# A change to a kernel

A Trainium2 kernel in raw Bass for eight cores. Each change is traced through the code before it is run; then its result is given, and at the end why.

## The inputs

From the reference program:

~~~python
D_MODEL = 1024
BATCH = 1
SEQ = 512
DEPTH = 1
CHUNK = 64
MIX_W = D_MODEL
GLA_HEADS = 4
GLA_DV = MIX_W // 2 // GLA_HEADS
GLA_DK = GLA_DV // 2
GLA_QK_W = GLA_HEADS * GLA_DK
GLA_V_W = GLA_HEADS * GLA_DV
GLA_RANK = 16
GLA_GATE_NORM = 16.0
ATT_HEADS = 8
ATT_DH = (MIX_W - GLA_V_W) // ATT_HEADS
ATT_W = ATT_HEADS * ATT_DH
BAND_CHUNKS = 8
BAND = (BAND_CHUNKS + 1) * CHUNK
REL_CLIP = 128
PEER_HEADS = 8
N_KEYS = 128
N_EXPERTS = N_KEYS * N_KEYS
PEER_DK = 256
PEER_TOPK = 16
PEER_BLOCK = 128
PLE_DIM = 256
RMS_EPS = 1e-6
SPLIT_SIZES = (GLA_QK_W, GLA_QK_W, GLA_V_W, GLA_RANK, GLA_V_W, ATT_W, ATT_W, ATT_W)
SPLIT_POINTS = tuple(int(v) for v in np.cumsum(SPLIT_SIZES)[:-1])
IN_W = sum(SPLIT_SIZES)
kernel_name = 'hybrid_gla_bandattn_peer_ple'
_drawn_inputs = setup_inputs
def setup_inputs(seed: int = 0) -> dict:
    key = jax.random.key(seed)
    ks = jax.random.split(key, 20)
    nrm = jax.random.normal
    D = D_MODEL
    return {
        'x': nrm(ks[0], (BATCH, SEQ, D), jnp.float32),
        'p': nrm(ks[1], (DEPTH, BATCH, SEQ, PLE_DIM), jnp.float32),
        'norm_mix': 1.0 + 0.02 * nrm(ks[2], (DEPTH, D), jnp.float32),
        'w_in': nrm(ks[3], (DEPTH, D, IN_W), jnp.float32) * D ** -0.5,
        'gla_gate_w2': nrm(ks[4], (DEPTH, GLA_RANK, GLA_QK_W), jnp.float32) * GLA_RANK ** -0.5,
        'gla_gate_b': 0.1 * nrm(ks[5], (DEPTH, GLA_QK_W), jnp.float32),
        'gla_head_norm': 1.0 + 0.02 * nrm(ks[6], (DEPTH, GLA_DV), jnp.float32),
        'rel_bias': 0.1 * nrm(ks[7], (DEPTH, ATT_HEADS, 2 * REL_CLIP + 1), jnp.float32),
        'w_out': nrm(ks[8], (DEPTH, MIX_W, D), jnp.float32) * MIX_W ** -0.5,
        'norm_ffn': 1.0 + 0.02 * nrm(ks[9], (DEPTH, D), jnp.float32),
        'peer_wq': nrm(ks[10], (DEPTH, D, PEER_HEADS * PEER_DK), jnp.float32) * D ** -0.5,
        'peer_subkeys': nrm(ks[11], (DEPTH, PEER_HEADS, 2, N_KEYS, PEER_DK // 2), jnp.float32) * (PEER_DK // 2) ** -0.5,
        'peer_u': nrm(ks[12], (DEPTH, N_EXPERTS, D), jnp.float32) * D ** -0.5,
        'peer_v': nrm(ks[13], (DEPTH, N_EXPERTS, D), jnp.float32) * PEER_HEADS ** -0.5,
        'norm_ple': 1.0 + 0.02 * nrm(ks[14], (DEPTH, D), jnp.float32),
        'w_ple_gate': nrm(ks[15], (DEPTH, D, D), jnp.float32) * D ** -0.5,
        'w_ple': nrm(ks[16], (DEPTH, PLE_DIM, D), jnp.float32) * PLE_DIM ** -0.5,
        'final_norm': 1.0 + 0.02 * nrm(ks[17], (D,), jnp.float32),
    }
def setup_inputs(seed=0):
    import zlib
    import numpy as np
    out = dict(_drawn_inputs(seed))
    spreads = {}
    factors = {'gla_head_norm': 3.385,
     'rel_bias': 4.03,
     'norm_ple': 193.778,
     'final_norm': 23.755,
     'norm_ffn': 3.591}
    for name, (base, spread) in spreads.items():
        noise = np.random.default_rng([zlib.crc32(name.encode()), seed]).standard_normal(out[name].shape)
        drawn = base * np.exp(spread * noise) if base else spread * noise
        out[name] = __import__('jax').numpy.asarray(drawn.astype(out[name].dtype))
    for name, factor in factors.items():
        out[name] = (out[name] * factor).astype(out[name].dtype)
    return out
~~~

## The kernel

This version passes the check below. Parts that the changes do not touch are left out, as marked.

~~~python
import numpy as np
import concourse.bass as bass
from concourse import mybir
F32 = mybir.dt.float32
F32R = mybir.dt.float32r
I32 = mybir.dt.int32
U32 = mybir.dt.uint32
ALU = mybir.AluOpType
ACT = mybir.ActivationFunctionType
AX = mybir.AxisListType
P = 128
CORES = 8
SEQ, D = 512, 1024
NT, ND = SEQ // P, D // P
CHUNK = 64
OWN = SEQ - CHUNK
GLA_HEADS, GLA_DK, GLA_DV, RANK = 4, 64, 128, 16
QK_W, V_W = GLA_HEADS * GLA_DK, GLA_HEADS * GLA_DV
NP = GLA_HEADS // 2
ATT_HEADS, ATT_DH = 8, 64
# ... lines 21 to 29 left out
PH, NKEYS, TOPK, DK = 8, 128, 16, 128
N_EXPERTS = NKEYS * NKEYS
ROUNDS = PH // 2
PAIRS = ROUNDS * TOPK
PLE = 256
KE = PLE // P
# ... lines 36 to 38 left out
UC = 256
U_GK, U_GQ, U_AK, U_AQ, U_GV, U_OG, U_AV = 0, 1, (2, 4), (3, 5), 6, 8, 10
U_OUT, U_WQ, U_GATE = 12, 16, 24
N_UNITS = 28
RAW, SPLIT = 4, 3
LAST = N_UNITS - 1
BY_POOL = (3, 7, 9)
LENT, BY_SEQ = 14, range(U_WQ, U_WQ + 2)
BY_PARTS = U_WQ
WHOLE = range(U_WQ + 2, U_GATE)
MADE = (*range(15), 16, 15, 17, *range(U_GATE, N_UNITS))
# ... lines 50 to 58 stand in the diff
        self.banks = banks
        self.full = [nc.alloc_semaphore(f"bank_full{b}") for b in range(len(banks))]
        self.free = [nc.alloc_semaphore(f"bank_free{b}") for b in range(len(banks))]
        self.jobs, self.uses, self.next = {}, [0] * len(banks), 0
    def plan(self, names, ring):
        for name in names:
            b = self.next % ring
            self.jobs[name] = (b, self.uses[b])
            self.uses[b] += 1
            self.next = b + 1
    def all_read(self, b):
        return self.free[b], self.uses[b]
    def at(self, name):
        return self.banks[self.jobs[name][0]]
    def is_free(self, name):
        b, n = self.jobs[name]
        return self.free[b], n
    def is_full(self, name):
        b, n = self.jobs[name]
        return self.full[b], n + 1
    def was_read(self, name):
        b, n = self.jobs[name]
        return self.free[b], n + 1
    def made(self, name):
        return self.full[self.jobs[name][0]], 1
    def read(self, name):
        return self.free[self.jobs[name][0]], 1
class Chain:
    def __init__(self, eng, sem):
        self.eng, self.sem, self.n = eng, sem, 0
# ... lines 89 to 93 left out
def build(nc, ins, out):
    sem = nc.alloc_semaphore
# ... lines 96 to 98 left out
    cursor = [base]
    def room(kib):
        at = cursor[0]
# ... lines 102 to 104 left out
    def at(name, shape, offset, dt=F32):
        return nc.alloc_sbuf_tensor_at(name, shape, dt, offset=offset)
    def own(name, shape, dt=F32):
        n = 4
        for s in shape[1:]:
            n *= s
        return at(name, shape, room((n + 31) // 32 * 32 / 1024), dt)
    KB = 1024
    a = room(48)
    XH, XL = at("xg_t_high", [P, ND, SEQ], a, F32R), at("xg_t_low", [P, ND, SEQ], a + 16 * KB, F32R)
    XT, VG, VA = at("x_t", [P, ND, SEQ], a + 32 * KB), \
# ... lines 116 to 122 stand in the diff
    KG, XF = at("gla_k_t", [P, NP, SEQ], b + 8 * KB), at("xf", [P, D], b + 8 * KB)
    OT = at("out_t", [P, ND, CHUNK], b + 8 * KB)
# ... lines 125 to 127 left out
    HF, HG = at("h_final_t", [P, ND, CHUNK], b + 16 * KB), at("h_final_gained_t", [P, ND, CHUNK], b + 18 * KB)
# ... lines 129 to 131 left out
    mask = at("valid", [P, SEQ], c + 8 * KB)
    GLR = at("glr_t", [P, SEQ], c + 10 * KB)
# ... lines 134 to 143 stand in the diff
    wl = [own(f"w_low{j}", [P, ND, UC], F32R) for j in range(SPLIT)]
    wh.append(at("w_high_lent", [P, ND, UC], b + 8 * KB, F32R))
# ... lines 146 to 152 left out
    ident, dup, ones = own("ident", [P, P]), own("dup", [P, P]), own("ones", [P, SEQ])
    causal = own("causal", [P, CHUNK], I32)
    eps = own("eps", [P, 1])
    raw_last, gain_t = own("w_raw_last", [P, ND, UC]), own("gains_t", [P, 4 * ND])
    x2_at = cursor[0]
    X2 = own("own_split", [P, ND, 2 * CHUNK], F32R)
# ... lines 159 to 164 left out
    MT = own("mixed_t", [P, ND, CHUNK])
    parted_at = cursor[0]
# ... lines 167 to 174 stand in the diff
    QH = at("att_q_high", [P, HP, P], rm_at, F32R)
    RM, w2 = own("gla_rms", [P, QK_W]), own("gate_w2", [P, QK_W])
    assert cursor[0] >= mixed_end
    HT = own("h_gained_t", [P, ND, CHUNK])
# ... lines 179 to 181 left out
    R2 = [own("halves01", [P, 2 * UC]), at("halves23", [P, 2 * UC], silu_at)]
    R = [R2[j // 2][:, j % 2 * UC:(j % 2 + 1) * UC] for j in range(4)]
# ... lines 184 to 186 left out
    w_emb = [at("w_ple0", [P, D], b + 16 * KB), own("w_ple1", [P, D])]
    p_t = own("p_t", [P, KE, CHUNK])
# ... lines 189 to 194 stand in the diff
    best, nbest = own("best", [P, ROUNDS, TOPK]), own("neg_best", [P, ROUNDS])
    pos, posf, exf = own("pos", [P, TOPK], U32), own("pos_f", [P, TOPK]), own("expert_f", [P, TOPK])
    expert, last_parts = own("expert", [P, PAIRS], U32), own("last_expert_parts", [P, 2 * PARTED], U32)
# ... lines 198 to 204 stand in the diff
        [("score", h) for h in range(HP)] + [("gv", 1, t) for t in range(NT)] + ["og0", "og1", "gla_o", ("av", 0, 0), "og_t"] + \
# ... lines 206 to 229 stand in the diff
    s_at0, s_mx, s_p, s_ri, s_pn = sem("gla_scores_cleared"), sem("att_max"), sem("att_exp"), sem("att_rinv_made"), \
        sem("att_normalised")
    s_sq, s_mt, s_mh, s_m2 = sem("gla_squared"), sem("gla_out_steps"), sem("mixed_high"), sem("mixed_split_made")
    s_sg, s_x2h, s_x2l = sem("out_gate_scaled"), sem("own_high"), sem("own_low")
    s_best, s_gexp, s_gate, s_idx, s_sel = sem("best_found"), sem("gate_exp_made"), sem("gate_steps"), \
        sem("experts_found"), sem("select_steps")
# ... lines 236 to 242 stand in the diff
    def low_done(n):
        mine = [k for k in MADE[:MADE.index(n) + 1] if (k in BY_POOL) == (n in BY_POOL)]
# ... lines 245 to 266 left out
    unit_last = ["gk1", "gq", "ak1", "aq0", "ak3", "aq1", ("gv", 0, NT - 1), ("gv", 1, NT - 1), "og0", "og1",
                 ("av", 0, NT - 1), ("av", 1, NT - 1)] + [f"wo{k}" for k in range(4)] + \
# ... lines 269 to 275 stand in the diff
        return k - o if o <= k < o + 6 else k % 2
    def was_folded(k):
# ... lines 278 to 280 left out
    with nc.Block() as block:
        @block.sync
        def _(sp):
            def unit(n):
                if n == BY_VALUES[0]:
                    sp.wait_ge(*ps.is_full("gla_o"))
                elif n in BY_KEYS:
                    sp.wait_ge(*ps.is_full("pv"))
                elif n == BY_MIXED[0]:
                    sp.wait_ge(*ps.is_full("wo3"))
# ... lines 291 to 297 stand in the diff
                    sp.wait_ge(*ps.was_read("og_t"))
                elif n >= RAW and n != LAST and n not in BY_SPARE:
                    sp.wait_ge(*low_done(before(n, raw_slot)))
                for d, to in raw_parts(n):
                    sp.dma_start(to.rearrange("p k n -> p (k n)"), ins["weights"][n, :, d.start * UC:d.stop * UC])\
                        .then_inc(s_raw[raw_slot(n)], 16)
# ... lines 304 to 335 left out
            for k in range(KE):
                sp.dma_start(w_emb[k][:], ins["w_ple"][:, k * D:(k + 1) * D]).then_inc(s_emb, 16)
            for n in range(U_AV, U_OUT):
                unit(n)
            for h in range(HP):
                sp.wait_ge(*ps.was_read(("score", h)))
# ... lines 342 to 349 stand in the diff
                sp.wait_ge(s_out, half + 1)
                sp.dma_start(out[:, half * SEQ // 2:(half + 1) * SEQ // 2], OT[:, mine, :].rearrange("p d t -> p (d t)"))\
                    .then_inc(s_stored, 16)
            sp.wait_ge(s_stored, 32)
        @block.gpsimd
        def _(pool):
# ... lines 356 to 372 left out
            def low(n):
                pool.wait_ge(*high_done(n))
# ... lines 375 to 385 stand in the diff
                nc.gpsimd.tensor_scalar(BIAS[:, h, 0:FAR], mask[:, 0:FAR], bias_far[:, h:h + 1], None, ALU.add)\
                    .then_inc(s_biased, 1)
                nc.gpsimd.tensor_tensor(BIAS[:, h, FAR:SEQ], BIAS[:, h, FAR:SEQ], mask[:, FAR:SEQ], ALU.add)\
# ... lines 389 to 406 stand in the diff
                    pool.wait_ge(s_val, j - RING + 1)
                if j < PAIRS - PARTED:
                    nc.gpsimd.indirect_dma_start(row[j % RING][:], None, ins["uv"], bass.IndirectOffsetOnAxis(
                        ap=expert[:, j:j + 1], axis=0)).then_inc(s_row[j % RING], 16)
# ... lines 411 to 424 left out
        def _(pe):
# ... lines 426 to 444 left out
            def halves(name, n, split, first=0, end=ND):
                if first == 0:
                    pe.wait_ge(*low_done(n))
                    pe.wait_ge(*ps.is_free(name))
                o, s = ps.at(name)[:, 0:UC], slot(n)
                for d in range(first, end):
                    mm(o, split[:, d, :], wh[s][:, d, :], start=(d == 0), stop=False)
                    last = mm(o, split[:, d, :], wl[s][:, d, :], start=False, stop=(d == ND - 1))
                if end == ND:
                    last.then_inc(*ps.made(name))
            def fold_t(name, k, part0=0, free=True):
                pe.wait_ge(*ps.was_read(parts[k]))
                if free:
                    pe.wait_ge(*ps.is_free(name))
                for i in range(2):
                    last = mm(ps.at(name)[:, (part0 + i) * CHUNK:(part0 + i + 1) * CHUNK], R[buffer(k)][:, i * P:(i + 1) * P],
                              dup[:, 0:CHUNK], start=True, stop=True)
                return last
# ... lines 463 to 560 left out
                    last = nc.tensor.transpose(ps.at(("p_t", h))[:, tok[t]], S[:, h, tok[t]], ident[:])
# ... lines 562 to 565 left out
            for h in range(HP):
                if h % 2 == 0:
                    for t in range(NT):
                        pe.wait_ge(*ps.was_read(("av", h // 2, t)))
                pe.wait_ge(*ps.was_read(("p_t", h)))
                for t in range(NT):
                    last = mm(ps.at("pv")[:, h * P:(h + 1) * P], VA[:, t, h * P:(h + 1) * P], PT[:, h, tok[t]],
# ... lines 573 to 583 stand in the diff
            halves("wo1", U_OUT + 1, M2, GLA_HEADS)
            add_t(0)
            halves("wo2", U_OUT + 2, M2, GLA_HEADS // 2)
            add_t(1)
# ... lines 588 to 593 stand in the diff
            halves(("wq", 0, 1), U_WQ + 1, X2, 0, ND // 2)
            pe.wait_ge(s_x2l, 3)
            for half in range(2):
                halves(("wq", 0, half), U_WQ + half, X2, ND // 2, ND - 2)
            pe.wait_ge(s_x2l, 4)
# ... lines 599 to 621 left out
            def query(r, half, side):
                name, n = ("q_t", r, half), U_WQ + 2 * r + half
                if side == 0:
                    pe.wait_ge(*raw_ready(n))
                    pe.wait_ge(*ps.is_free(name))
# ... lines 627 to 629 left out
                if side == 1:
# ... lines 631 to 661 stand in the diff
            for side in range(2):
                query(1, 1, side)
            for r in range(ROUNDS):
                for i in range(TOPK):
# ... lines 666 to 687 stand in the diff
                pe.wait_ge(s_hs, k + 1)
                for d in (2 * k, 2 * k + 1):
                    last = mm(ps.at("final")[:, 0:CHUNK], ones[:, 0:P], HS[:, d, :], start=(d == 0), stop=(d == ND - 1))
                if k == 3:
                    last.then_inc(*ps.made("final"))
            def fold_gate(k):
                fold_t(f"g{k}_t", 11 + k).then_inc(*ps.made(f"g{k}_t"))
            pe.wait_ge(s_x2l, 5)
# ... lines 696 to 701 stand in the diff
            fold_gate(0)
# ... lines 703 to 711 left out
        def _(act):
            A = nc.scalar.activation
# ... lines 714 to 736 left out
            def halves(name, **factor):
                k = parts.index(name)
                act.wait_ge(*ps.is_full(name))
                if before(k, buffer) is not None:
                    act.wait_ge(*was_folded(before(k, buffer)))
                A(R[buffer(k)][:], ps.at(name)[:, 0:UC], ACT.Copy, **factor).then_inc(*ps.read(name))
# ... lines 743 to 787 left out
            A(QC[:], QC[:], ACT.Exp, scale=1.0 / GATE_NORM).then_inc(s_chain_a, 1)
            high(7)
            high(8)
            def value_rows(v, half, t):
                name, to = (v, half, t), VG if v == "gv" else VA
                act.wait_ge(*ps.is_full(name))
# ... lines 794 to 800 stand in the diff
            for i in range(2):
                act.wait_ge(*ps.was_read(f"aq{i}_t"))
            A(QH[:], QBD[:], ACT.Copy).then_inc(s_kqh, 1)
# ... lines 804 to 831 left out
            act.wait_ge(*ps.is_full("pv"))
            for par in range(2):
                mine = slice(par * ATT_DH, (par + 1) * ATT_DH)
                A(M2[mine, GLA_HEADS:ND, 0:CHUNK],
# ... lines 836 to 845 stand in the diff
                act.wait_ge(*ps.was_read(f"wo{k}_t"))
                A(X2[:, 2 * k:2 * k + 2, 0:CHUNK], HT[:, 2 * k:2 * k + 2, :], ACT.Copy).then_inc(s_x2h, 1)
            def query_t(r, half):
                act.wait_ge(*ps.is_full(("q_t", r, half)))
                if r:
                    act.wait_ge(*ps.is_full(("sc", r - 1)))
# ... lines 852 to 861 left out
            for half in range(2):
                halves(("wq", 0, half))
# ... lines 864 to 873 stand in the diff
                  accum_out=gsum[:, r:r + 1]).then_inc(s_gexp, 1)
            gate_exp(0)
            act.wait_ge(*ps.is_full("value"))
            A(value[:].rearrange("p d t -> p (d t)"), ps.at("value")[:], ACT.Copy).then_inc(*ps.read("value"))
            for r in range(ROUNDS):
                for i in range(TOPK):
# ... lines 880 to 888 left out
                    for n, where in ((U_GATE, (1, 14)), (U_GATE + 1, (3, 0)), (U_GATE + 2, (3, 3)), (LAST, (3, 6))):
                        for half in range(2):
# ... lines 891 to 919 stand in the diff
        @block.vector
        def _(dve):
# ... lines 922 to 937 left out
            def invert(k):
                dve.wait_ge(s_rms, k + 1)
                V_.reciprocal(rstd[:, k:k + 1], rms[:, k:k + 1]).then_inc(s_rstd, 1)
                dve.wait_ge(s_rstd, k + 1)
# ... lines 942 to 989 left out
            V_.scalar_tensor_tensor(out=QG[:], in0=ps.at("gq_t")[:, 0:P].rearrange("p (m t) -> p m t", m=NP),
                                    scalar=GLA_DK ** -0.5, in1=RB[:, OWN:SEQ].unsqueeze(1).broadcast_to([P, NP, CHUNK]),
                                    op0=ALU.mult, op1=ALU.mult).then_inc(*ps.read("gq_t"))
# ... lines 993 to 1103 left out
            for par in range(2):
                mine = slice(par * ATT_DH, (par + 1) * ATT_DH)
                dve.wait_ge(s_mh, 2 + par)
                last = V_.tensor_tensor(M2[mine, GLA_HEADS:ND, CHUNK:2 * CHUNK],
                                        ps.at("pv")[mine, :].rearrange("p (h t) -> p h t", h=HP)
                                        [:, :, par * CHUNK:(par + 1) * CHUNK],
                                        M2[mine, GLA_HEADS:ND, 0:CHUNK].bitcast(F32), ALU.subtract)
# ... lines 1111 to 1128 stand in the diff
                if k == 1:
                    low(BY_SEQ[1])
# ... lines 1131 to 1199 left out
            def gates(r):
                dve.wait_ge(s_gexp, r + 1)
                V_.reciprocal(ginv[:, r:r + 1], gsum[:, r:r + 1]).then_inc(s_gate, 1)
                dve.wait_ge(s_gate, 2 * r + 1)
                g = gate[:, r * TOPK:(r + 1) * TOPK]
                V_.tensor_scalar(g, g, ginv[:, r:r + 1], None, ALU.mult).then_inc(s_gate, 1)
# ... lines 1206 to 1213 stand in the diff
                V_.scalar_tensor_tensor(out=u, in0=u, scalar=1.0, in1=XF[:], op0=ALU.mult, op1=ALU.mult,
                                        accum_out=acts[:, j:j + 1]).then_inc(s_dot, 1)
# ... lines 1216 to 1222 stand in the diff
            found(0, 1, 2)
            found(0, 2, FOUND)
# ... lines 1225 to 1233 stand in the diff
            for r in range(ROUNDS):
                for i in range(TOPK):
# ... lines 1236 to 1253 left out
                            gates(r + 1)
                    for n, where in ((U_GATE, (2, 2)), (U_GATE + 1, (3, 2)), (U_GATE + 2, (3, 5)), (LAST, (3, 8))):
# ... lines 1256 to 1278 stand in the diff
            dve.wait_ge(s_hg, ND)
            for half in range(2):
                mine = slice(half * ND // 2, (half + 1) * ND // 2)
                V_.tensor_tensor(OT[:, mine, :], HG[:, mine, :], final[:].unsqueeze(1).broadcast_to([P, ND // 2, CHUNK]),
                                 ALU.mult).then_inc(s_out, 1)
_SHAPES = {
# ... lines 1285 to 1291 stand in the diff
    import concourse.bacc as bacc
    from concourse.bass_utils import run_bass_kernel_spmd
    nc = bacc.Bacc("TRN2", target_bir_lowering=False, num_devices=CORES, dynamic_dma_scratch_size=4096)
    ins = {n: nc.dram_tensor(n, s, F32, kind="ExternalInput").ap() for n, s in _SHAPES.items()}
# ... lines 1296 to 1303 left out
    wq = np.asarray(peer_wq)[0].reshape(D, 2, ROUNDS, UC).transpose(0, 2, 1, 3).reshape(D, PH * UC)
# ... lines 1305 to 1311 left out
    shared = {
# ... lines 1313 to 1316 left out
        "head_norm": np.asarray(gla_head_norm)[0].reshape(P, 1),
        "bias_near": by_pair(table[:, where]),
# ... lines 1319 to 1324 stand in the diff
        "w_ple": np.ascontiguousarray(rows(np.asarray(w_ple)[0])).reshape(P, KE * D),
    }
    seq, emb = np.asarray(x)[0], np.asarray(p)[0, 0]
    in_maps = []
    for core in range(CORES):
        seen = (core + 1) * CHUNK
        pad = SEQ - seen
        own = emb[core * CHUNK:seen].T
        valid = np.zeros((1, SEQ), np.float32)
        valid[:, :pad] = NEG
        mine = np.concatenate([np.zeros((pad, D), seq.dtype), seq[:seen]])
# ... lines 1336 to 1345 left out
~~~

## The check

Each version is built for the chip and then run in the instruction-level simulator with its race detector on. The run must end, and the outputs must be finite and agree with the reference within bounds. A version can fail by a data race, a semaphore race, a deadlock, NaN or inf, wrong values, a read of memory that it has not written, or a refusal by the build. The simulator fills memory that was never written with NaN and refuses most reads of bytes that still belong to an earlier tile. The race detector takes semaphore waits and drains, with what follows from them, as order. Queue order serves between TensorE's matmuls and transposes, except in the row-tile case below; on another engine it does not order a compute instruction's write after an earlier compute instruction's read, whatever the distance. It also counts as data races, when nothing orders them, two engines on one PSUM bank and 32-partition quadrant, reads included; two matmuls from different row tiles of one tiling mode into one bank and quadrant; and two Pool instructions in which different Q7 cores both read or both write the same 16 partitions, the cores being counted from each operand's start partition. A wait on an engine's compute instruction covers its earlier compute instructions. Most reads of SBUF or PSUM bytes last written under another tensor's name are refused, padding included.

## Change 1, to the kernel above

~~~diff
--- before.py
+++ after.py
@@ -50,9 +50,9 @@
 BY_VALUES, BY_SPARE, BY_MIXED, BY_KEYS = range(U_WQ + 2, U_WQ + 3), range(U_WQ + 3, U_WQ + 4), range(U_GATE, U_GATE + 2), range(U_GATE + 2, U_GATE + 3)
 G_MIX, G_FFN, G_PLE, G_FINAL = 0, ND, 2 * ND, 3 * ND
 FOUND = TOPK // 2
-RING, DIAGS, H_ROW, VALUE_ROW = 6, 4, 3, 4
+RING, DIAGS, GAIN_ROW, VALUE_ROW = 6, 4, 5, 4
 PARTED = 2
-PSUM_RING = 6
+PSUM_RING = 7
 WARM = 4
 class Banks:
     def __init__(self, nc, banks):
@@ -116,7 +116,7 @@
         at("gla_values", [P, NT, V_W], a + 32 * KB), at("att_values", [P, NT, ATT_W], a + 40 * KB)
     KH = at("att_k_high", [P, HP, SEQ], a + 40 * KB, F32R)
     row = [at(f"expert_row{j}", [P, 2 * D], a + 8 * KB * j) for j in range(RING)]
-    H0, H = at("h_mixed", [P, D], a + 8 * KB * H_ROW), at("h", [P, D], a + 8 * KB)
+    GR, XROW = at("gain_rows", [P, D], a + 8 * KB * GAIN_ROW), at("x_own_rows", [P, D], a + 8 * KB * GAIN_ROW + 4 * KB)
     b = room(20)
     XR = [at(f"x_rows{t}", [P, D], b + (0, 4, 12, 16)[t] * KB) for t in range(NT)]
     KT, KL, PT = at("att_k_t", [P, HP, SEQ], b), at("att_k_low", [P, HP, SEQ], b, F32R), at("att_p_t", [P, HP, SEQ], b)
@@ -134,10 +134,10 @@
     w_rank, WR = at("w_rank", [P, ND, RANK], c + 12 * KB), at("w_rank_split", [P, ND, P // RANK, RANK], c, F32R)
     causal_f = at("causal_f", [P, CHUNK], c + 14 * KB)
     QT, rest = at("peer_q_t", [P, 4, CHUNK], c + 8 * KB), at("rest", [P, 2, NKEYS], c + 9 * KB)
-    diag = [at(f"diag{j}", [P, P], c + 10 * KB + j * KB // 2) for j in range(DIAGS)]
-    Z = [at(f"ple_gate{j}", [P, 2, CHUNK], c + (8 + j) * KB) for j in range(2)]
+    diag = [at(f"diag{j}", [P, CHUNK], c + 10 * KB + j * KB // 4) for j in range(DIAGS)]
+    Z = [at(f"ple_gate{j}", [P, 2, CHUNK], c + 8 * KB + j * KB // 2) for j in range(4)]
     value = at("ple_value_t", [P, ND, CHUNK], c + 12 * KB)
-    XI, HS = at("x_own_t", [P, ND, CHUNK], c + 14 * KB), at("h_final_squares_t", [P, ND, CHUNK], c + 14 * KB)
+    HS = at("h_squares_t", [P, ND, CHUNK], c + 14 * KB)
     raw_at = cursor[0]
     raw = [own(f"w_raw{j}", [P, ND, UC]) for j in range(RAW)]
     wh = [own(f"w_high{j}", [P, ND, UC], F32R) for j in range(SPLIT)]
@@ -167,8 +167,7 @@
     RB = own("rstd_rows", [P, SEQ])
     QC = own("own_sums", [P, NP, 2, CHUNK])
     QG, Q2 = own("gla_q", [P, NP, CHUNK]), own("gla_q_scaled", [P, NP, 2, CHUNK])
-    XO = own("x_own_gained_t", [P, ND, CHUNK])
-    XI_IN = at("x_own_t_in", [P, ND, CHUNK], cursor[0])
+    XI = own("x_own_t", [P, ND, CHUNK])
     QL = at("att_q_low", [P, HP, P], cursor[0], F32R)
     QBD = own("att_q_blocks", [P, HP, P])
     rm_at = cursor[0]
@@ -189,6 +188,7 @@
     nmax, rsum, rinv = own("att_nmax", [P, HP]), own("att_rsum", [P, HP]), own("att_rinv", [P, HP])
     ssq, rms, rstd = own("ssq", [P, NT + 2]), own("rms", [P, NT + 2]), own("rstd", [P, NT + 2])
     iota = own("iota", [P, NCAND])
+    ssq_half, sum_t, gate_rstd = own("own_ssq", [P, 2]), own("h_ssq_t", [P, CHUNK]), own("gate_rstd", [P, CHUNK])
     final, table_probe = own("final_rstd", [P, CHUNK]), own("table_probe", [P, 1])
     top, idx = own("top", [P, 2, TOPK]), own("top_idx", [P, 2, TOPK], U32)
     cv, cr, ce = own("cand_values", [P, NCAND]), own("cand_rest", [P, NCAND]), own("cand_experts", [P, NCAND])
@@ -198,7 +198,7 @@
     gate, gsum, ginv = own("gate", [P, PAIRS]), own("gate_sum", [P, ROUNDS]), own("gate_inv", [P, ROUNDS])
     acts, gel = own("acts", [P, PAIRS]), own("gelu", [P, PAIRS])
     bank = [nc.alloc_psum_tensor(f"bank{j}", [P, SEQ], F32) for j in range(8)]
-    acc = bank[PSUM_RING:]
+    acc = bank[PSUM_RING]
     ps = Banks(nc, bank)
     early = ["gk0", "gk1", "glr", "gq", "ak0", "rb", "ak1", "z0", "z1", "aq0", "gq_t", "ak2", "ak3", "aq1", ("gv", 0, 0),
              "aq0_t", "aq1_t"] + [("gv", 0, t) for t in range(1, NT)] + ["gla_s0", "gla_s1"] + \
@@ -206,24 +206,26 @@
         [("av", 0, 1), "gla_ssq", ("av", 0, 2), ("av", 0, 3)] + [("p_t", h) for h in range(HP)] + \
         [("av", 1, t) for t in range(NT)] + ["pv"]
     ps.plan(early, len(bank))
-    late = ["wo0", "wo1", "wo0_t", "wo2", "wo1_t", "wo3", "wo2_t", ("wq", 0, 0), ("wq", 0, 1), "wo3_t",
-            ("q_t", 0, 0), ("q_t", 0, 1), ("sc", 0), "gain0", "gain1", "value"]
+    late = ["wo0", "wo1", "wo0_t", "wo2", "wo1_t", "wo3", "wo2_t", "h0", ("wq", 0, 0), ("wq", 0, 1), "wo3_t",
+            ("q_t", 0, 0), ("q_t", 0, 1), ("sc", 0), "h1", "value"]
     for r in range(1, ROUNDS):
         late += [("q_t", r, 0), ("q_t", r, 1), ("sc", r)]
-    ps.plan(late + ["g0", "g1", "g2", "g3", "g0_t", "g1_t", "g2_t", "g3_t", "final"], PSUM_RING)
+    ps.plan(late + ["g0", "ssq", "g1", "g2", "g3", "g0_t", "g1_t", "g2_t", "g3_t", "final"], PSUM_RING)
     s_xt, s_x, s_gain, s_rank, s_small = [sem(f"x_t_loaded{d}") for d in range(ND)], \
         [sem(f"x_loaded{t}") for t in range(NT)], sem("gains_t_loaded"), sem("rank_loaded"), sem("small_loaded")
     s_raw0, s_hi0, s_lo0 = [sem(f"first_raw_loaded{i}") for i in range(3)], sem("first_high"), sem("first_low")
     s_bias, s_xi, s_keys, s_emb, s_pt_in = sem("bias_loaded"), sem("x_own_loaded"), sem("keys_loaded"), \
         sem("w_ple_loaded"), sem("p_loaded")
-    s_h0, s_h0_used = sem("h_mixed_copied"), sem("h_mixed_used")
-    s_xi_moved, s_hmade = sem("x_own_moved"), sem("h_made")
+    s_rows, s_xf = sem("own_rows_loaded"), sem("xf_made")
+    s_kept, s_hmade = sem("h_kept"), sem("h_made")
+    s_sq_t, s_sum_t, s_gate_rstd, s_z = sem("h_squared"), sem("h_ssq_made"), sem("gate_rstd_made"), sem("ple_gate_scaled")
+    s_zv = sem("ple_gate_valued")
     s_raw = [sem(f"raw_loaded{j}") for j in range(len(raw))]
     s_hi, s_gate_hi, s_lo_pool, s_lo_dve = sem("weights_high"), sem("gate_weights_high"), sem("weights_low_pool"), sem("weights_low_dve")
     s_const, s_dconst, s_biased, s_iota = sem("pool_consts"), sem("dve_consts"), sem("bias_masked"), sem("iota_made")
     s_ssq, s_rms, s_rstd, s_rd = sem("ssq_made"), sem("rms_made"), sem("rstd_made"), sem("rstd_diag_made")
-    s_xh, s_xl, s_wr, s_own, s_xo = sem("xg_t_high_made"), sem("xg_t_low_made"), sem("rank_weights_split"), \
-        sem("own_split_made"), sem("x_own_gained")
+    s_xh, s_xl, s_wr, s_own = sem("xg_t_high_made"), sem("xg_t_low_made"), sem("rank_weights_split"), \
+        sem("own_split_made")
     s_kqh, s_kql = sem("att_k_q_high"), sem("att_k_q_low")
     s_gz, s_w2 = sem("glr_split_made"), sem("gate_w2_split")
     s_chain_a, s_chain_d, s_kq = sem("gate_chain_act"), sem("gate_chain_dve"), sem("gla_k_q_scaled")
@@ -236,7 +238,6 @@
     s_row = [sem(f"expert_row_in{j}") for j in range(RING)]
     s_last_u, s_last_idx = [sem(f"last_expert_u_in{k}") for k in range(PARTED)], sem("last_expert_parts_found")
     s_dot, s_gelu, s_diag, s_val = sem("acts_made"), sem("gelu_made"), sem("diag_made"), sem("rows_added")
-    s_acc_a, s_acc_d, s_ht = sem("experts_added_act"), sem("experts_added_dve"), sem("h_transposed")
     s_gm, s_hf, s_hs, s_hg = sem("ple_gated"), sem("h_final"), sem("h_final_squared"), \
         sem("h_final_gained")
     s_table, s_final, s_out, s_stored = sem("tables_in"), sem("final_rstd_made"), sem("out_made"), sem("out_stored")
@@ -269,7 +270,7 @@
         [("wq", 0, half) for half in range(2)] + [("q_t", r, half) for r in range(1, ROUNDS) for half in range(2)] + \
         [f"g{k}" for k in range(4)]
     parts = ["gq", "aq0", "aq1", "og0", "og1"] + [u for n, u in enumerate(unit_last) if n >= U_OUT and n not in WHOLE]
-    folds = ["gq_t", "aq0_t", "aq1_t", "og_t", "og_t"] + [f"wo{k}_t" for k in range(4)] + \
+    folds = ["gq_t", "aq0_t", "aq1_t", "og_t", "og_t"] + [None] * 4 + \
         [("q_t", 0, half) for half in range(2)] + [f"g{k}_t" for k in range(4)]
     def buffer(k):
         o = parts.index("wo0")
@@ -291,7 +292,7 @@
                     sp.wait_ge(s_x2l, 4)
                 elif n == BY_MIXED[1]:
                     sp.wait_ge(s_x2l, 4)
-                    sp.wait_ge(s_xi_moved, 1)
+                    sp.wait_ge(s_kept, 1)
                     sp.wait_ge(*ps.is_full(("q_t", 0, 1)))
                 elif n == BY_PARTS:
                     sp.wait_ge(*ps.is_full("og1"))
@@ -342,8 +343,14 @@
             sp.dma_start(keys_t[:].rearrange("p u n -> p (u n)"), ins["keys_t"]).then_inc(s_keys, 16)
             for n in (*range(U_OUT, U_WQ), BY_VALUES[0], BY_PARTS):
                 unit(n)
-            sp.dma_start(XI_IN[:].rearrange("p d t -> p (d t)"), ins["x_own_t"]).then_inc(s_xi, 16)
-            for n in (U_WQ + 1, BY_SPARE[0], U_WQ + 4, U_WQ + 5, LAST, *BY_KEYS, U_WQ + 6, U_WQ + 7, *BY_MIXED):
+            sp.dma_start(XI[:].rearrange("p d t -> p (d t)"), ins["x_own_t"]).then_inc(s_xi, 16)
+            for n in (U_WQ + 1, BY_SPARE[0], U_WQ + 4, U_WQ + 5, LAST):
+                unit(n)
+            sp.wait_ge(*ps.is_full("pv"))
+            for half in range(2):
+                sp.dma_start(XROW[half * CHUNK:(half + 1) * CHUNK, :], ins["x"][OWN:SEQ, :]).then_inc(s_rows, 16)
+            sp.dma_start(GR[:], ins["gain_ffn"].broadcast_to([P, D])).then_inc(s_rows, 16)
+            for n in (*BY_KEYS, U_WQ + 6, U_WQ + 7, *BY_MIXED):
                 unit(n)
             for half in range(2):
                 mine = slice(half * ND // 2, (half + 1) * ND // 2)
@@ -375,11 +382,6 @@
                 s = slot(n)
                 nc.gpsimd.tensor_tensor(wl[s][:], raw[raw_slot(n)][:], wh[s][:].bitcast(F32), ALU.subtract)\
                     .then_inc(s_lo_pool, 1)
-            pool.wait_ge(s_gain, 16)
-            for d in range(ND):
-                pool.wait_ge(s_xt[d], 16)
-                nc.gpsimd.tensor_scalar(XO[:, d, :], XT[:, d, OWN:SEQ], gain_t[:, G_FFN + d:G_FFN + d + 1], None, ALU.mult)\
-                    .then_inc(s_xo, 1)
             low(3)
             pool.wait_ge(s_bias, 48)
             for h in range(HP):
@@ -389,18 +391,13 @@
                     .then_inc(s_biased, 1)
             low(7)
             low(9)
-            pool.wait_ge(s_xi, 16)
-            pool.wait_ge(*ps.is_full("wo2"))
-            nc.gpsimd.tensor_copy(XI[:], XI_IN[:]).then_inc(s_xi_moved, 1)
             for j in range(PAIRS):
                 if j == 0:
                     pool.wait_ge(*ps.is_full(("wq", 0, 1)))
                 if j < 3 or j % FOUND == 0:
                     pool.wait_ge(s_idx, j + 1 if j < 2 else j // FOUND * FOUND + FOUND)
-                if j == H_ROW:
-                    pool.wait_ge(s_h0_used, 1)
-                    for g in range(2):
-                        pool.wait_ge(*ps.was_read(f"gain{g}"))
+                if j == GAIN_ROW:
+                    pool.wait_ge(s_xf, 2)
                 if j == VALUE_ROW:
                     pool.wait_ge(*ps.is_full(unit_last[BY_VALUES[0]]))
                 elif j >= RING:
@@ -573,11 +570,33 @@
                               start=(t == 0), stop=(t == NT - 1))
             last.then_inc(*ps.made("pv"))
             def add_t(k):
-                fold_t(f"wo{k}_t", 5 + k).then_inc(*ps.made(f"wo{k}_t"))
+                pe.wait_ge(*ps.was_read(f"wo{k}"))
+                pe.wait_ge(*ps.is_free(f"wo{k}_t"))
+                o = ps.at(f"wo{k}_t")
+                mm(o[:, 0:P], ident[:], XI[:, 2 * k:2 * k + 2, :].rearrange("p d t -> p (d t)"), start=True, stop=False)
+                for i in range(2):
+                    last = mm(o[:, i * CHUNK:(i + 1) * CHUNK], R[buffer(5 + k)][:, i * P:(i + 1) * P], dup[:, 0:CHUNK],
+                              start=False, stop=(i == 1))
+                last.then_inc(*ps.made(f"wo{k}_t"))
+            def kept_t():
+                pe.wait_ge(*ps.all_read(PSUM_RING))
+                mm(acc[:], ident[:], XI[:].rearrange("p d t -> p (d t)"), start=True, stop=False)
+                for d in range(ND):
+                    last = mm(acc[:, d * CHUNK:(d + 1) * CHUNK], R[buffer(5 + d // 2)][:, d % 2 * P:(d % 2 + 1) * P],
+                              dup[:, 0:CHUNK], start=False, stop=False)
+                last.then_inc(s_kept, 1)
+            def own_rows(g):
+                pe.wait_ge(*ps.is_free(f"h{g}"))
+                for k in (2 * g, 2 * g + 1):
+                    pe.wait_ge(*ps.was_read(f"wo{k}"))
+                mm(ps.at(f"h{g}")[:], dup[:], R2[g][:], start=True, stop=False).then_inc(s_hmade, 1)
+                pe.wait_ge(s_rows, 48)
+                mm(ps.at(f"h{g}")[:], ident[:], XROW[:, g * SEQ:(g + 1) * SEQ], start=False, stop=True).then_inc(*ps.made(f"h{g}"))
             pe.wait_ge(s_m2, 1)
             halves("wo0", U_OUT, M2, 0, GLA_HEADS)
             halves("wo1", U_OUT + 1, M2, 0, GLA_HEADS)
             halves("wo2", U_OUT + 2, M2, 0, GLA_HEADS // 2)
+            pe.wait_ge(s_xi, 16)
             pe.wait_ge(s_m2, 2)
             pe.wait_ge(*ps.was_read("pv"))
             halves("wo0", U_OUT, M2, GLA_HEADS)
@@ -588,6 +607,7 @@
             halves("wo3", U_OUT + 3, M2, 0, ND // 2)
             add_t(2)
             halves("wo3", U_OUT + 3, M2, ND // 2)
+            own_rows(0)
             pe.wait_ge(s_x2l, 2)
             halves(("wq", 0, 0), U_WQ, X2, 0, ND // 2)
             add_t(3)
@@ -631,31 +651,10 @@
                     last.then_inc(*ps.made(name))
             query_t()
             key_scores(0)
-            pe.wait_ge(s_xi_moved, 1)
-            for g in range(2):
-                pe.wait_ge(*ps.all_read(PSUM_RING + g))
-                for half in range(2):
-                    for d in range(4):
-                        last = mm(acc[g][half * CHUNK:(half + 1) * CHUNK, d * P:(d + 1) * P], XI[:, 4 * g + d, :], ident[:],
-                                  start=(d == 0), stop=False)
-            for g in range(2):
-                for k in (2 * g, 2 * g + 1):
-                    pe.wait_ge(*ps.was_read(f"wo{k}"))
-                mm(acc[g][:], dup[:], R2[g][:], start=False, stop=True).then_inc(s_hmade, 1)
-            for g in range(2):
-                name = f"gain{g}"
-                pe.wait_ge(*ps.is_free(name))
-                for d in range(4):
-                    c = G_FFN + 4 * g + d
-                    last = mm(ps.at(name)[:, d * P:(d + 1) * P], gain_t[:, c:c + 1].broadcast_to([P, P]), ident[:],
-                              start=True, stop=True)
-                last.then_inc(*ps.made(name))
+            own_rows(1)
+            kept_t()
             for side in range(2):
                 query(1, 0, side)
-            for g in range(2):
-                pe.wait_ge(s_h0, g + 1)
-                last = mm(acc[g][:], ident[:], H0[:, g * SEQ:(g + 1) * SEQ], start=True, stop=False)
-            last.then_inc(s_h0_used, 1)
             pe.wait_ge(s_emb, 16 * KE)
             pe.wait_ge(s_pt_in, 16)
             embed()
@@ -666,22 +665,15 @@
                     j = r * TOPK + i
                     pe.wait_ge(s_row[j % RING], 16 * (j // RING + 1))
                     pe.wait_ge(s_diag, j + 1)
-                    for half in range(2):
-                        last = mm(acc[half][:], diag[j % DIAGS][:], row[j % RING][:, D + half * SEQ:D + (half + 1) * SEQ],
+                    for d in range(ND):
+                        last = mm(acc[:, d * CHUNK:(d + 1) * CHUNK], row[j % RING][:, D + d * P:D + (d + 1) * P], diag[j % DIAGS][:],
                                   start=False, stop=(j == PAIRS - 1))
-                        if half or j == PAIRS - 1:
-                            last.then_inc(s_val, 1)
+                    last.then_inc(s_val, 1)
                     if r + 1 < ROUNDS:
                         if r and i < 4:
                             query(r + 1, i // 2, i % 2)
                         elif i == 5:
                             key_scores(r + 1)
-            for g in range(2):
-                pe.wait_ge(s_acc_d if g else s_acc_a, 1)
-                for d in range(4):
-                    last = nc.tensor.transpose(acc[g][:, d * CHUNK:(d + 1) * CHUNK],
-                                               H[0:CHUNK, (4 * g + d) * P:(4 * g + d + 1) * P], ident[0:CHUNK, 0:CHUNK])
-                last.then_inc(s_ht, 1)
             def squares(k):
                 if k == 0:
                     pe.wait_ge(*ps.is_free("final"))
@@ -696,6 +688,9 @@
             halves("g0", U_GATE, X2, 0, ND // 2)
             pe.wait_ge(s_x2l, 6)
             halves("g0", U_GATE, X2, ND // 2)
+            pe.wait_ge(*ps.is_free("ssq"))
+            pe.wait_ge(s_sum_t, 1)
+            mm(ps.at("ssq")[:, 0:CHUNK], ones[:, 0:P], sum_t[:], start=True, stop=True).then_inc(*ps.made("ssq"))
             halves("g1", U_GATE + 1, X2)
             halves("g2", U_GATE + 2, X2)
             halves("g3", U_GATE + 3, X2, 0, 2)
@@ -794,7 +789,6 @@
                 A(to[:, t, half * UC:(half + 1) * UC], ps.at(name)[:, 0:UC], ACT.Copy, scale=rstd[:, t:t + 1]).then_inc(*ps.read(name))
             act.wait_ge(s_rstd, NT)
             value_rows("gv", 0, 0)
-            act.wait_ge(s_xo, ND)
             for h in range(HP):
                 act.wait_ge(*ps.was_read(f"ak{h}"))
             A(KH[:], KT[:], ACT.Copy).then_inc(s_kqh, 1)
@@ -836,10 +830,6 @@
                   ps.at("pv")[mine, :].rearrange("p (h t) -> p h t", h=HP)[:, :, par * CHUNK:(par + 1) * CHUNK], ACT.Copy)\
                     .then_inc(s_mh, 1)
             high(BY_SEQ[1])
-            def own_norm(k, h, junk):
-                A(junk, h[:], ACT.Square, accum_out=ssq[:, k:k + 1]).then_inc(s_ssq, 1)
-                act.wait_ge(s_ssq, k + 1)
-                A(rms[:, k:k + 1], ssq[:, k:k + 1], ACT.Sqrt, scale=1.0 / D, bias=eps[:]).then_inc(s_rms, 1)
             def own_high(k):
                 if k == 0:
                     act.wait_ge(*low_done(BY_PARTS))
@@ -864,10 +854,12 @@
             for half in range(2):
                 query_t(0, half)
             for g in range(2):
-                act.wait_ge(s_hmade, g + 1)
-                A(H0[:, g * SEQ:(g + 1) * SEQ], acc[g][:], ACT.Copy).then_inc(s_h0, 1)
-            act.wait_ge(s_h0, 2)
-            own_norm(NT, H0, XF[:])
+                act.wait_ge(*ps.is_full(f"h{g}"))
+                A(XF[:, g * SEQ:(g + 1) * SEQ], ps.at(f"h{g}")[:], ACT.Square, accum_out=ssq_half[:, g:g + 1]).then_inc(s_ssq, 1)
+            act.wait_ge(s_ssq, NT + 2)
+            A(rms[:, 0:2], ssq_half[:], ACT.Copy, accum_out=ssq[:, NT:NT + 1]).then_inc(s_ssq, 1)
+            act.wait_ge(s_ssq, NT + 3)
+            A(rms[:, NT:NT + 1], ssq[:, NT:NT + 1], ACT.Sqrt, scale=1.0 / D, bias=eps[:]).then_inc(s_rms, 1)
             def gate_exp(r):
                 act.wait_ge(s_best, r + 1)
                 A(gate[:, r * TOPK:(r + 1) * TOPK], best[:, r, :], ACT.Exp, scale=rstd[:, NT:NT + 1], bias=nbest[:, r:r + 1],
@@ -891,29 +883,28 @@
                             if where == (r, i - half):
                                 high_gate(n, half)
             act.wait_ge(s_val, PAIRS)
-            A(H[:, 0:SEQ], acc[0][:], ACT.Copy).then_inc(s_acc_a, 1)
             for g in range(2):
-                act.wait_ge(s_ht, g + 1)
-                A(X2[:, 4 * g:4 * g + 4, 0:CHUNK], acc[g][:, 0:UC].rearrange("p (d t) -> p d t", d=4), ACT.Copy)\
+                A(X2[:, 4 * g:4 * g + 4, 0:CHUNK], acc[:, g * UC:(g + 1) * UC].rearrange("p (d t) -> p d t", d=4), ACT.Copy)\
                     .then_inc(s_x2h, 1)
-            act.wait_ge(s_acc_d, 1)
-            own_norm(NT + 1, H, row[0][:, 0:D])
+            A(HS[:].rearrange("p d t -> p (d t)"), acc[:], ACT.Square).then_inc(s_sq_t, 1)
             act.wait_ge(s_table, 1)
+            A(table_probe[:], eps[:], ACT.Sqrt).then_inc(s_table, 1)
+            halves("g0")
+            act.wait_ge(*ps.is_full("ssq"))
+            A(gate_rstd[:], ps.at("ssq")[:, 0:CHUNK], ACT.Sqrt, scale=1.0 / D, bias=eps[:]).then_inc(*ps.read("ssq"))
+            act.wait_ge(s_table, 2)
             A(table_probe[:], eps[:], ACT.Sigmoid).then_inc(s_table, 1)
             def sigmoid(k):
-                act.wait_ge(*ps.is_full(f"g{k}_t"))
-                if k >= 2:
-                    act.wait_ge(s_hf, k - 1)
-                A(Z[k % 2][:].rearrange("p d t -> p (d t)"), ps.at(f"g{k}_t")[:, 0:P], ACT.Sigmoid)\
-                    .then_inc(*ps.read(f"g{k}_t"))
-            act.wait_ge(s_rstd, NT + 2)
-            for k in range(4):
-                if k == 3:
-                    for earlier in range(3):
-                        sigmoid(earlier)
-                halves(f"g{k}", scale=rstd[:, NT + 1:NT + 2])
+                act.wait_ge(s_z, k + 1)
+                A(Z[k][:], Z[k][:], ACT.Sigmoid).then_inc(s_gm, 1)
+            for k in range(1, 3):
+                halves(f"g{k}")
+            for k in range(3):
+                sigmoid(k)
+                if k == 1:
+                    halves("g3")
             sigmoid(3)
-            act.wait_ge(s_table, 2)
+            act.wait_ge(s_table, 3)
             A(table_probe[:], eps[:], ACT.Sqrt).then_inc(s_table, 1)
             act.wait_ge(*ps.is_full("final"))
             A(final[:], ps.at("final")[:, 0:CHUNK], ACT.Sqrt, scale=1.0 / D, bias=eps[:]).then_inc(*ps.read("final"))
@@ -1111,18 +1102,15 @@
                 last.then_inc(*(ps.read("pv") if par else (s_m2, 1)))
             low(15)
             def add_t(k):
-                name = f"wo{k}_t"
-                dve.wait_ge(*ps.is_full(name))
-                for d in (2 * k, 2 * k + 1):
-                    o = ps.at(name)[:, (d % 2) * CHUNK:(d % 2 + 1) * CHUNK]
-                    last = V_.scalar_tensor_tensor(out=HT[:, d, :], in0=o, scalar=gain_t[:, G_FFN + d:G_FFN + d + 1],
-                                                   in1=XO[:, d, :], op0=ALU.mult, op1=ALU.add)
-                last.then_inc(*ps.read(name))
+                dve.wait_ge(*ps.is_full(f"wo{k}_t"))
+                mine = slice(2 * k, 2 * k + 2)
+                V_.tensor_tensor(HT[:, mine, :], ps.at(f"wo{k}_t")[:, 0:P].rearrange("p (d t) -> p d t", d=2),
+                                 gain_t[:, G_FFN + 2 * k:G_FFN + 2 * k + 2].unsqueeze(2).broadcast_to([P, 2, CHUNK]), ALU.mult)\
+                    .then_inc(*ps.read(f"wo{k}_t"))
             def own_low(k):
                 dve.wait_ge(s_x2h, k + 1)
                 V_.tensor_tensor(X2[:, 2 * k:2 * k + 2, CHUNK:2 * CHUNK], HT[:, 2 * k:2 * k + 2, :],
                                  X2[:, 2 * k:2 * k + 2, 0:CHUNK].bitcast(F32), ALU.subtract).then_inc(s_x2l, 1)
-            dve.wait_ge(s_xo, ND)
             for k in range(4):
                 add_t(k)
                 own_low(k)
@@ -1206,8 +1194,7 @@
                 dve.wait_ge(s_gate, 2 * r + 2)
             def weigh(j):
                 if j == 0:
-                    for g in range(2):
-                        dve.wait_ge(*ps.was_read(f"gain{g}"))
+                    dve.wait_ge(s_xf, 2)
                 u = row[j % RING][:, 0:D]
                 dve.wait_ge(*((s_row[j % RING], 16 * (j // RING + 1)) if j < PAIRS - PARTED
                               else (s_last_u[j - PAIRS + PARTED], 16)))
@@ -1216,7 +1203,7 @@
                 if j >= DIAGS:
                     dve.wait_ge(s_val, j - DIAGS + 1)
                 dve.wait_ge(s_gelu, j + 1)
-                V_.tensor_scalar(diag[j % DIAGS][:], dup[:], gel[:, j:j + 1], gate[:, j:j + 1], ALU.mult, ALU.mult)\
+                V_.tensor_scalar(diag[j % DIAGS][:], dup[:, 0:CHUNK], gel[:, j:j + 1], gate[:, j:j + 1], ALU.mult, ALU.mult)\
                     .then_inc(s_diag, 1)
             best_keys(0)
             candidates(0)
@@ -1225,9 +1212,9 @@
             invert(NT)
             for g in range(2):
                 mine = slice(g * SEQ, (g + 1) * SEQ)
-                dve.wait_ge(*ps.is_full(f"gain{g}"))
-                V_.scalar_tensor_tensor(out=XF[:, mine], in0=H0[:, mine], scalar=rstd[:, NT:NT + 1],
-                                        in1=ps.at(f"gain{g}")[:], op0=ALU.mult, op1=ALU.mult).then_inc(*ps.read(f"gain{g}"))
+                dve.wait_ge(*ps.is_full(f"h{g}"))
+                V_.scalar_tensor_tensor(out=XF[:, mine], in0=ps.at(f"h{g}")[:], scalar=rstd[:, NT:NT + 1], in1=GR[:, mine],
+                                        op0=ALU.mult, op1=ALU.mult).then_inc(s_xf, 1)
             second_best(0)
             found(0, FOUND, TOPK)
             gates(0)
@@ -1256,23 +1243,37 @@
                         for half in range(2):
                             if where == (r, i - half):
                                 low_gate(n, half)
-            dve.wait_ge(s_val, PAIRS + 1)
-            V_.tensor_copy(H[:, SEQ:D], acc[1][:]).then_inc(s_acc_d, 1)
             for g in range(2):
                 dve.wait_ge(s_x2h, 4 + g + 1)
-                V_.tensor_tensor(X2[:, 4 * g:4 * g + 4, CHUNK:2 * CHUNK], acc[g][:, 0:UC].rearrange("p (d t) -> p d t", d=4),
+                V_.tensor_tensor(X2[:, 4 * g:4 * g + 4, CHUNK:2 * CHUNK], acc[:, g * UC:(g + 1) * UC].rearrange("p (d t) -> p d t", d=4),
                                  X2[:, 4 * g:4 * g + 4, 0:CHUNK].bitcast(F32), ALU.subtract).then_inc(s_x2l, 1)
-            invert(NT + 1)
-            dve.wait_ge(*ps.was_read("value"))
-            for k in range(4):
+            dve.wait_ge(s_sq_t, 1)
+            V_.tensor_reduce(sum_t[:], HS[:].rearrange("p d t -> p t d"), AX.X, ALU.add).then_inc(s_sum_t, 1)
+            dve.wait_ge(*ps.was_read("ssq"))
+            V_.reciprocal(gate_rstd[:], gate_rstd[:]).then_inc(s_gate_rstd, 1)
+            dve.wait_ge(s_gate_rstd, 1)
+            def gate_scaled(k):
+                dve.wait_ge(*ps.is_full(f"g{k}_t"))
+                V_.tensor_tensor(Z[k][:], ps.at(f"g{k}_t")[:, 0:P].rearrange("p (d t) -> p d t", d=2),
+                                 gate_rstd[:].unsqueeze(1).broadcast_to([P, 2, CHUNK]), ALU.mult).then_inc(s_z, 1)
+            def gated(k):
                 mine = slice(2 * k, 2 * k + 2)
-                dve.wait_ge(*ps.was_read(f"g{k}_t"))
-                V_.tensor_tensor(Z[k % 2][:], Z[k % 2][:], value[:, mine, :], ALU.mult).then_inc(s_gm, 1)
                 dve.wait_ge(s_gm, k + 1)
-                V_.tensor_tensor(HF[:, mine, :], Z[k % 2][:], acc[k // 2][:, k % 2 * P:(k % 2 + 1) * P]
-                                 .rearrange("p (d t) -> p d t", d=2), ALU.add).then_inc(s_hf, 1)
+                V_.tensor_tensor(Z[k][:], Z[k][:], value[:, mine, :], ALU.mult).then_inc(s_zv, 1)
+                dve.wait_ge(s_zv, k + 1)
+                V_.tensor_tensor(HF[:, mine, :], Z[k][:], acc[:, k * P:(k + 1) * P].rearrange("p (d t) -> p d t", d=2),
+                                 ALU.add).then_inc(s_hf, 1)
                 dve.wait_ge(s_hf, k + 1)
                 V_.tensor_tensor(HS[:, mine, :], HF[:, mine, :], HF[:, mine, :], ALU.mult).then_inc(s_hs, 1)
+            dve.wait_ge(*ps.was_read("value"))
+            gate_scaled(0)
+            gate_scaled(1)
+            gated(0)
+            gate_scaled(2)
+            gated(1)
+            gate_scaled(3)
+            gated(2)
+            gated(3)
             dve.wait_ge(*ps.was_read("final"))
             V_.reciprocal(final[:], final[:]).then_inc(s_final, 1)
             dve.wait_ge(s_final, 1)
@@ -1285,7 +1286,7 @@
     "x": (SEQ, D), "x_t": (P, ND * SEQ), "valid": (1, SEQ), "weights": (N_UNITS, P, ND * UC), "w_rank": (P, ND * RANK),
     "gate_w2": (P, QK_W), "gate_b": (P, NP), "head_norm": (P, 1), "bias_near": (P, HP, NEAR), "bias_far": (P, HP),
     "gains_t": (P, 4 * ND), "x_own_t": (P, ND * CHUNK), "keys_t": (P, 2 * PH * NKEYS),
-    "uv": (N_EXPERTS, 2 * D), "p_t": (P, KE * CHUNK), "w_ple": (P, KE * D),
+    "uv": (N_EXPERTS, 2 * D), "gain_ffn": (1, D), "p_t": (P, KE * CHUNK), "w_ple": (P, KE * D),
 }
 def kernel(x, p, norm_mix, w_in, gla_gate_w2, gla_gate_b, gla_head_norm, rel_bias, w_out, norm_ffn, peer_wq, peer_subkeys,
            peer_u, peer_v, norm_ple, w_ple_gate, w_ple, final_norm):
@@ -1319,6 +1320,7 @@
         "bias_far": by_pair(np.repeat(table[:, 2 * REL_CLIP:], CHUNK, axis=1)).reshape(P, HP),
         "gains_t": np.concatenate([np.asarray(g).reshape(ND, P).T for g in (norm_mix, norm_ffn, norm_ple, final_norm)],
                                   axis=1),
+        "gain_ffn": np.asarray(norm_ffn).reshape(1, D),
         "keys_t": np.ascontiguousarray(np.asarray(peer_subkeys)[0].reshape(2 * PH, NKEYS, DK).transpose(2, 0, 1))
         .reshape(P, 2 * PH * NKEYS),
         "uv": np.concatenate([np.asarray(peer_u)[0], np.asarray(peer_v)[0]], axis=1),
~~~

### Trace

1. The diff in order.
- Constants: `GAIN_ROW` is 5, `PSUM_RING` goes from 6 to 7.
- `GR` and `XROW` at a+40 KB and a+44 KB (row slot 5) replace `H0` and `H`.
- `diag` shrinks to [P, 64]. There are four 512-byte `Z` tiles at c+8 KB. `HS` stays at c+14 KB, and `XI` takes the place of `XO`.
- New small tiles: `ssq_half`, `sum_t`, `gate_rstd`.
- `acc` is one bank, number 7.
- The late plan loses `gain0` and `gain1` and gains `h0`, `h1` and `ssq`.
- New semaphores: `s_rows`, `s_xf`, `s_kept`, `s_sq_t`, `s_sum_t`, `s_gate_rstd`, `s_z`, `s_zv`.
- `folds` gets four `None`.
- SP: `XI` is loaded directly, `XROW` and `GR` are loaded after `pv`, and `BY_MIXED[1]` waits on `s_kept`.
- Pool: the `XO` and `XI` work goes, and the wait for row 5 is `s_xf` 2.
- PE: new `add_t`, `kept_t` and `own_rows`, transposed expert sums, and an `ssq` matmul.
- ACT: own norm from PSUM, and a new gate tail.
- DVE: new `add_t`, `XF` from PSUM, and a new tail.
- Host: `gain_ffn`.

2. Row slot 5. `VA`, `KH` and the upper half of `XT` occupied a+40..48 KB. SP issues `sp.wait_ge(*ps.is_full("pv"))` before both loads, and the `pv` matmuls are the last readers of `VA`. Three DMAs add 48 to `s_rows`, which matches `pe.wait_ge(s_rows, 48)`. Each half of `XROW` gets 64 rows and `GR` gets a [1, D] broadcast. The gather into `row[5]` waits `s_xf` 2, which follows DVE's second read of `GR` and, through `is_full("h1")`, PE's reads of `XROW`. Closed.

3. Can `s_rows` come too late for `own_rows(0)`? On SP the loads sit behind units such as U_WQ+4 and U_WQ+5, which wait for low halves of earlier units. The latest visible candidate is `low(BY_SEQ[1])` at k == 1 on DVE. That needs `wo1_t`, and PE issues `add_t(1)` before `own_rows(0)`. The slot map is left out, but nothing printed makes that low half depend on `own_rows(0)`. No cycle is shown here.

4. `XI`. It is loaded by DMA under its own name, and `pe.wait_ge(s_xi, 16)` precedes the first `add_t`. Its last reader is `kept_t`, which increments `s_kept`, and `BY_MIXED[1]` waits for that. In `add_t` the identity matmul writes 128 columns with `start=True`, then two 64-column matmuls accumulate. There is one group in the bank, which suits the Trainium skill's PSUM page: `first_mm` clears bits over the whole bank and later matmuls add. Closed.

5. PSUM plan, early part. The names count 15 through `("gv", 0, 0)`, 17 with the two `aq_t`, 20, 22, 26, 30, 35 through `og_t`, 39, 43, 47, and 48 with `pv`. With ring 8, `pv` is in bank 7 and `next` becomes 8. Each of the eight banks has 6 uses.

6. PSUM plan, late part, `b = self.next % 7`, starting at 8 % 7 = 1:
- wo0 1, wo1 2, wo0_t 3, wo2 4, wo1_t 5, wo3 6, wo2_t 0
- h0 1, wq00 2, wq01 3, wo3_t 4, q00 5, q01 6, sc0 0
- h1 1, value 2, and so on.

`h0` has list index 7 and `h1` index 14. They are exactly one ring apart, so they share a bank whatever the starting bank, here bank 1. The use numbers on bank 1 are wo0 = 6, h0 = 7, h1 = 8.

7. Who frees bank 1 between `h0` and `h1`? `own_rows(1)` begins `pe.wait_ge(*ps.is_free(f"h{g}"))`, which is free[1] ≥ 8. The six early jobs and wo0 contribute 7, one `ps.read` each. The eighth must come from a reader of `h0`.
- ACT's reader is `A(XF[...], ps.at(f"h{g}")[:], ACT.Square, accum_out=...).then_inc(s_ssq, 1)`. It increments `s_ssq` only.
- DVE's reader is `V_.scalar_tensor_tensor(out=XF[:, mine], in0=ps.at(f"h{g}")[:], ...).then_inc(s_xf, 1)`. It increments `s_xf` only.

The removed DVE line ended in `ps.read(f"gain{g}")`; its successor has no counterpart. Could a left-out line do it? `h0` is a new name, absent from the old plan. An unchanged line naming it would have failed in the passing version's `jobs` lookup, so none can.

8. The count is followed through the program. PE runs `own_rows(0)`, the wq work, `query_t()` and `key_scores(0)`, then reaches `own_rows(1)` with free[1] = 7 and waits for 8. The next jobs on bank 1 after `h1` are sc2 and g2, both later on PE, so neither can supply the increment. ACT passes `h0`, then waits at `is_full("h1")`. DVE reaches `invert(NT)` and waits for `s_rms` NT+1, which needs ACT's sum over both halves. Pool stops at row 5 on `s_xf` 2, and SP at `BY_MIXED[1]` on `s_kept`. All of them hang from PE.

9. Is this only a missing count? No. DVE's read of `h0` needs `rstd[:, NT]`, that needs the squares of `h1`, and `h1` needs the bank that `h0` still occupies. The data dependence is itself a cycle when the two share a bank.

10. Before that point, could something fail sooner?
- `own_rows(0)` writes bank 1 after wo0 was read, and waits for the reads of wo0 and wo1 before using `R2[0]`.
- ACT's junk in `XF` lies over `w_high_lent`, whose last PE reader is wo2, earlier than `h0` in completion order.
- DVE's `add_t` takes one PSUM input plus a broadcast of `gain_t`. The wait that covers `gain_t` is not printed.
- `folds` holding `None` matters only in `was_folded`, whose body is left out. `s_hmade` is still incremented with no printed waiter, so its use cannot be settled from the printed lines.
- The new own tiles add about 0.5 KB, too little to sum.

No earlier failure shows.

11. Remaining places, briefly.
- `kept_t` waits for all 6 reads of bank 7, `pv` included, then opens one group over 512 columns. The expert matmuls give row.T @ diag, [128, 64] for each d, which tiles acc exactly.
- `rms[:, 0:2]` is overwritten after ACT had waited `s_rstd` NT, so the reciprocals that read it are done.
- `Z[2]` and `Z[3]` lie over `rest`, and DVE reaches them through `g{k}_t`, far behind.
- `ssq` (bank 6) is read by ACT with `ps.read("ssq")`.

The run does not get to the tail.

12. Weighing. Step 7 gives a wait for 8 on a semaphore that can reach only 7, on every schedule, and step 9 shows the cycle in the data too. The unseen `was_folded` body is a small chance of a build error. The forecast is that PE stops at `is_free("h1")` and the kernel deadlocks.

Verdict before the run: it deadlocks (chance of passing: 3 in 100).

### Result

The version deadlocked.

~~~text
DeadlockException: Deadlock detected!
simulate(): machine quiescent with 18 timeline(s) still parked — deadlock:
  Core 0: PE waits for ACT, ACT waits for PE.
  Core 0: PE is stuck at I-1626 (EventSe
~~~

## Why change 1 failed

Another version passed the same check. Against the failing version (the hunks that bear on the fault; 6 others are left out):

~~~diff
--- before.py
+++ after.py
@@ -52,7 +52,7 @@
 FOUND = TOPK // 2
 RING, DIAGS, GAIN_ROW, VALUE_ROW = 6, 4, 5, 4
 PARTED = 2
-PSUM_RING = 7
+PSUM_RING = 6
 WARM = 4
 class Banks:
     def __init__(self, nc, banks):
@@ -63,6 +63,9 @@
     def plan(self, names, ring):
         for name in names:
             b = self.next % ring
+            if name is None:
+                self.next = b + 1
+                continue
             self.jobs[name] = (b, self.uses[b])
             self.uses[b] += 1
             self.next = b + 1
@@ -198,7 +201,7 @@
     gate, gsum, ginv = own("gate", [P, PAIRS]), own("gate_sum", [P, ROUNDS]), own("gate_inv", [P, ROUNDS])
     acts, gel = own("acts", [P, PAIRS]), own("gelu", [P, PAIRS])
     bank = [nc.alloc_psum_tensor(f"bank{j}", [P, SEQ], F32) for j in range(8)]
-    acc = bank[PSUM_RING]
+    acc = bank[PSUM_RING:]
     ps = Banks(nc, bank)
     early = ["gk0", "gk1", "glr", "gq", "ak0", "rb", "ak1", "z0", "z1", "aq0", "gq_t", "ak2", "ak3", "aq1", ("gv", 0, 0),
              "aq0_t", "aq1_t"] + [("gv", 0, t) for t in range(1, NT)] + ["gla_s0", "gla_s1"] + \
@@ -207,7 +210,7 @@
         [("av", 1, t) for t in range(NT)] + ["pv"]
     ps.plan(early, len(bank))
     late = ["wo0", "wo1", "wo0_t", "wo2", "wo1_t", "wo3", "wo2_t", "h0", ("wq", 0, 0), ("wq", 0, 1), "wo3_t",
-            ("q_t", 0, 0), ("q_t", 0, 1), ("sc", 0), "h1", "value"]
+            ("q_t", 0, 0), ("q_t", 0, 1), None, ("sc", 0), "h1", "value"]
     for r in range(1, ROUNDS):
         late += [("q_t", r, 0), ("q_t", r, 1), ("sc", r)]
     ps.plan(late + ["g0", "ssq", "g1", "g2", "g3", "g0_t", "g1_t", "g2_t", "g3_t", "final"], PSUM_RING)
@@ -884,9 +889,11 @@
                                 high_gate(n, half)
             act.wait_ge(s_val, PAIRS)
             for g in range(2):
-                A(X2[:, 4 * g:4 * g + 4, 0:CHUNK], acc[:, g * UC:(g + 1) * UC].rearrange("p (d t) -> p d t", d=4), ACT.Copy)\
+                A(X2[:, 4 * g:4 * g + 4, 0:CHUNK], acc[g][:, 0:UC].rearrange("p (d t) -> p d t", d=4), ACT.Copy)\
                     .then_inc(s_x2h, 1)
-            A(HS[:].rearrange("p d t -> p (d t)"), acc[:], ACT.Square).then_inc(s_sq_t, 1)
+            for g in range(2):
+                act.wait_ge(s_x2l, 4 + g + 1)
+                A(HS[:, 4 * g:4 * g + 4, :], acc[g][:, 0:UC].rearrange("p (d t) -> p d t", d=4), ACT.Square).then_inc(s_sq_t, 1)
             act.wait_ge(s_table, 1)
             A(table_probe[:], eps[:], ACT.Sqrt).then_inc(s_table, 1)
             halves("g0")
@@ -1214,7 +1222,7 @@
                 mine = slice(g * SEQ, (g + 1) * SEQ)
                 dve.wait_ge(*ps.is_full(f"h{g}"))
                 V_.scalar_tensor_tensor(out=XF[:, mine], in0=ps.at(f"h{g}")[:], scalar=rstd[:, NT:NT + 1], in1=GR[:, mine],
-                                        op0=ALU.mult, op1=ALU.mult).then_inc(s_xf, 1)
+                                        op0=ALU.mult, op1=ALU.mult).then_inc(*ps.read(f"h{g}"))
             second_best(0)
             found(0, FOUND, TOPK)
             gates(0)
@@ -1245,9 +1253,9 @@
                                 low_gate(n, half)
             for g in range(2):
                 dve.wait_ge(s_x2h, 4 + g + 1)
-                V_.tensor_tensor(X2[:, 4 * g:4 * g + 4, CHUNK:2 * CHUNK], acc[:, g * UC:(g + 1) * UC].rearrange("p (d t) -> p d t", d=4),
+                V_.tensor_tensor(X2[:, 4 * g:4 * g + 4, CHUNK:2 * CHUNK], acc[g][:, 0:UC].rearrange("p (d t) -> p d t", d=4),
                                  X2[:, 4 * g:4 * g + 4, 0:CHUNK].bitcast(F32), ALU.subtract).then_inc(s_x2l, 1)
-            dve.wait_ge(s_sq_t, 1)
+            dve.wait_ge(s_sq_t, 2)
             V_.tensor_reduce(sum_t[:], HS[:].rearrange("p d t -> p t d"), AX.X, ALU.add).then_inc(s_sum_t, 1)
             dve.wait_ge(*ps.was_read("ssq"))
             V_.reciprocal(gate_rstd[:], gate_rstd[:]).then_inc(s_gate_rstd, 1)
~~~

The message is cut off before it names a semaphore, but the code fixes the wait. `pv` leaves `next` at 8, and 8 % 7 = 1. In `late`, `h0` is index 7 and `h1` index 14, so both take bank 1, with use numbers 7 and 8. The second `own_rows` begins `pe.wait_ge(*ps.is_free(f"h{g}"))`, which needs count 8. Six early jobs and `wo0` give 7. The two readers of `h0` end in `.then_inc(s_ssq, 1)` and `.then_inc(s_xf, 1)`, so nobody returns the bank. PE stops before making `h1`, and ACT stops at `is_full("h1")`, which fits the reported "PE waits for ACT, ACT waits for PE".

Crediting the bank would not be enough. DVE reads `h0` only after `invert(NT)`, which needs the squares of `h1`.

The repair cures both. DVE's `XF` instruction ends in `ps.read(f"h{g}")`. With `PSUM_RING = 6`, `h0` gets bank 3 and `h1` bank 5. The `None` moves `("sc", 0)` from bank 3, where PE would wait for the same late read, to bank 4.

In the original kernel the reads of `gain0` and `gain1` ended in `ps.read`, and the own rows stood in the two `acc` banks. The rule is the code's own `Banks` count. A chip would hang too, since the semaphore cannot reach 8.

The trace in hindsight. Steps 6, 7 and 9 decided it, and their bank and use numbers recount correctly.

Step 8 is false in "Pool stops at row 5 on `s_xf` 2". At j == 4 Pool waits for `unit_last[18]`, which is `("q_t", 1, 0)`, made after `own_rows(1)`, so it stops one row earlier. SP's stop at `BY_MIXED[1]` rested on left-out slot maps.

Step 11 missed a second fault. After `s_x2h` 5, DVE's subtraction reads `acc` while ACT's second copy and Square read the same bank, with nothing between them. The passing version does not have it: two banks, and `act.wait_ge(s_x2l, 4 + g + 1)` before each Square. Not run.

The result settles step 3's doubt: PE waits for ACT, not for SP's rows. `was_folded` caused no build error.

To carry over. When new jobs enter a counted PSUM ring, recompute each bank and use number, and check that every job whose bank is waited for later has one reader that returns its bank. Check also that this read does not depend on a later job waiting for the same bank.
